# A change to a kernel

A Trainium2 kernel in raw Bass. Each change is traced through the code before it is run; then its result is given, and at the end why.

## The inputs

From the reference program:

~~~python
D_MODEL = 1024
BATCH = 1
SEQ = 512
DEPTH = 2
DEC_BATCH = 1
DEC_SEQ = 64
PAST_LEN = 128
CHUNK = 64
N_A = DEPTH // 2
N_B = DEPTH - N_A
RET_HEADS = 4
RET_DK = D_MODEL // RET_HEADS
RET_DV = 2 * RET_DK
RET_V = RET_HEADS * RET_DV
FOX_HEADS = 16
FOX_DH = D_MODEL // FOX_HEADS
FOX_W = FOX_HEADS * FOX_DH
D_FF = 2816
Q_BLOCK = 128
ROPE_BASE = 10000.0
EPS = 1e-6
kernel_name = "yoco_retention_fox_macaron_stream"
_drawn_inputs = setup_inputs
def setup_inputs(seed: int = 0) -> dict:
    key = jax.random.key(seed)
    ks = jax.random.split(key, 24)
    nrm = lambda k, shape, scale: jax.random.normal(k, shape, jnp.float32) * scale
    gain = lambda k, shape: 1.0 + 0.05 * jax.random.normal(k, shape, jnp.float32)
    return {
        'x_prompt': nrm(ks[0], (BATCH, SEQ, D_MODEL), 1.0),
        'x_sample': nrm(ks[1], (DEC_BATCH, DEC_SEQ, D_MODEL), 1.0),
        'state_ret': nrm(ks[2], (N_A, DEC_BATCH, RET_HEADS, RET_DK, RET_DV), 0.1),
        'cache_k': nrm(ks[3], (DEC_BATCH, PAST_LEN, FOX_HEADS, FOX_DH), 1.0),
        'cache_v': nrm(ks[4], (DEC_BATCH, PAST_LEN, FOX_HEADS, FOX_DH), 1.0),
        'cache_logf': jax.nn.log_sigmoid(3.0 + nrm(ks[5], (DEC_BATCH, PAST_LEN, FOX_HEADS), 1.0)),
        'ffn1_g': gain(ks[6], (DEPTH, D_MODEL)),
        'ffn1_w_in': nrm(ks[7], (DEPTH, D_MODEL, 2 * D_FF), D_MODEL ** -0.5),
        'ffn1_w_out': nrm(ks[8], (DEPTH, D_FF, D_MODEL), D_FF ** -0.5),
        'mix_g': gain(ks[9], (DEPTH, D_MODEL)),
        'ffn2_g': gain(ks[10], (DEPTH, D_MODEL)),
        'ffn2_w_in': nrm(ks[11], (DEPTH, D_MODEL, 2 * D_FF), D_MODEL ** -0.5),
        'ffn2_w_out': nrm(ks[12], (DEPTH, D_FF, D_MODEL), D_FF ** -0.5),
        'ret_w_in': nrm(ks[13], (N_A, D_MODEL, 2 * D_MODEL + 2 * RET_V), D_MODEL ** -0.5),
        'ret_gn_g': gain(ks[14], (N_A, RET_V)),
        'ret_w_out': nrm(ks[15], (N_A, RET_V, D_MODEL), RET_V ** -0.5),
        'kv_g': gain(ks[16], (D_MODEL,)),
        'fox_w_kvf': nrm(ks[17], (D_MODEL, 2 * FOX_W + FOX_HEADS), D_MODEL ** -0.5),
        'fox_b_f': jnp.linspace(1.0, 5.0, FOX_HEADS, dtype=jnp.float32) + nrm(ks[18], (FOX_HEADS,), 0.1),
        'fox_w_q': nrm(ks[19], (N_B, D_MODEL, FOX_W), D_MODEL ** -0.5),
        'fox_w_out': nrm(ks[20], (N_B, FOX_W, D_MODEL), FOX_W ** -0.5),
        'final_g': gain(ks[21], (D_MODEL,)),
    }
def setup_inputs(seed=0):
    import zlib
    import numpy as np
    out = dict(_drawn_inputs(seed))
    spreads = {}
    factors = {'state_ret': 6.378, 'cache_logf': 4.347}
    for name, (base, spread) in spreads.items():
        noise = np.random.default_rng([zlib.crc32(name.encode()), seed]).standard_normal(out[name].shape)
        drawn = base * np.exp(spread * noise) if base else spread * noise
        out[name] = __import__('jax').numpy.asarray(drawn.astype(out[name].dtype))
    for name, factor in factors.items():
        out[name] = (out[name] * factor).astype(out[name].dtype)
    return out
~~~

## The kernel

This version passes the check below. Parts that the changes do not touch are left out, as marked.

~~~python
from contextlib import ExitStack
import numpy as np
import concourse.bass as bass
from concourse import mybir
F32 = mybir.dt.float32
F32R = mybir.dt.float32r
BF16 = mybir.dt.bfloat16
I32 = mybir.dt.int32
ALU = mybir.AluOpType
ACT = mybir.ActivationFunctionType
AX_X = mybir.AxisListType.X
P = 128
D = 1024
KD = D // P
TP, TS = 512, 64
T = TP + TS
TA = T // 2
CUTS = ((0, TA), (TA, T))
PAST = 128
FF = 2816
KF = FF // P
# ... lines 22 to 25 left out
CHUNK = 64
FOX_HEADS = 16
PAIRS = FOX_HEADS // 2
EPS = 1e-6
RAW, SPLIT = 4, 2
DEEP = 4
# ... lines 32 to 41 stand in the diff
BANK = [0, 2, 1, 0, 3, 2, 3]
SUMS = [S1, DIF, S2, S4]
TT = 5
ROWS = [P, P, P, P, TS]
KEYS = [128 * (i + 1) for i in range(4)]
SOFF = [0, 128, 384, 768]
# ... lines 48 to 50 left out
S_PLACE = ({3: (2, 0), 2: (3, 0), 0: (3, 384), 1: (6, 0)}, {3: (4, 0), 2: (5, 0), 0: (5, 384), 1: (7, 0)})
# ... lines 52 to 56 left out
PT_PLACE = (((2, 0), (3, 0), (6, 0)), ((4, 0), (5, 0), (6, 256)))
# ... lines 58 to 60 left out
S_BANK_RET = [5, 7, 4, 6, 5]
# ... lines 62 to 101 left out
def encoder(nc, A, O):
    sections, group0 = [], {}
    def ffn_sections(name):
        for part, (j0, n) in enumerate(FF_PARTS):
# ... lines 106 to 115 left out
    for n, (name, units, kt) in enumerate(sections):
# ... lines 117 to 120 left out
        at += units
    opening = {group0[name, part]: first[f"{name}_out{part}"] for name, part in group0}
    closing = {first[f"{name}_out{part}"]: group0[name, part] + FF_PARTS[part][1] for name, part in group0}
    plain, sums, apart = [[(kind, q) for q in range(n)] for kind, n in (("plain", KD), ("sums", QUADS), ("apart", QUADS))]
    x_order = [plain + sums, plain + sums, sums + plain,
               plain[:5] + sums[:1] + plain[5:6] + sums[1:3] + plain[6:] + sums[3:]]
    x_at = {}
    for n, order in enumerate(x_order):
# ... lines 129 to 142 stand in the diff
            comes(g, (S1, G12) if g > a0 else ())
            for a in more:
                comes(a, (G11, DIF))
            comes(g, (U22,))
            for a in more:
                comes(a, (S2,))
            comes(g, (S4,))
# ... lines 150 to 164 left out
    with ExitStack() as ctx:
# ... lines 166 to 176 left out
        xh = sb("fixed", "xh", [P, KD, T], F32R)
        xl = sb("fixed", "xl", [P, KD, T], F32R)
        raw = sb("fixed", "raw", [P, RAW, KD, P])
        wh = sb("fixed", "wh", [P, 4 * RING, P], F32R)
        wl = sb("fixed", "wl", [P, 4 * RING, P], F32R)
# ... lines 182 to 186 left out
        rstd = sb("fixed", "rstd", [P, T])
        nv, ny, nt = [sb("fixed", n, [P, TT]) for n in ("nv", "ny", "nt")]
        place["sums"] = place["fixed"]
        dg = sb("fixed", "dg", [P, T])
# ... lines 191 to 195 left out
        ones = sb("fixed", "ones", [P, P])
# ... lines 197 to 206 left out
        acth = sb("ffn", "acth", [P, KD, T], F32R)
        actl = sb("ffn", "actl", [P, KD, T], F32R)
        place["tail"] = place["ffn"]
        u2, u4 = [sb("ffn", n, [P, 2, TA]) for n in ("u2", "u4")]
        place["entry"] = place["ffn"]
        gate = sb("ffn", "gate", [P, 2, T])
# ... lines 213 to 215 left out
        up = sb("ffn", "up", [P, 2, T])
        mix = sb("ffn", "mix", [P, 2, 3, TA])
        xmh = sb("ffn", "xmh", [P, QUADS, 3, TA], F32R)
        xml = sb("ffn", "xml", [P, QUADS, 3, TA], F32R)
# ... lines 220 to 291 left out
        ps = ctx.enter_context(nc.psum_tensor("ps", [P, 8, 512], F32))
        def unit_psum(s, ring=2):
            return pair_psum(2 * (s % ring))
        def pair_psum(bank):
            end = 512 * (bank + 1)
            return ps[:, :, :].rearrange("p b c -> p (b c)")[:, end - TA:end - TA + T]
# ... lines 298 to 304 left out
        factor_ready = [sem(f"factor_ready_{n}") for n in names]
        made = [sem(f"made_{n}") for n in names]
        seeded1 = sem("seeded1")
        seeded2 = sem("seeded2")
        pair_hi_ready = sem("pair_hi_ready")
        pair_lo_ready = sem("pair_lo_ready")
        pair_done = sem("pair_done")
        u2_ready = sem("u2_ready")
        u4_ready = sem("u4_ready")
        late_ready = sem("late_ready")
        prod_ready = sem("prod_ready")
        up_ready = sem("up_ready")
        scaled_ready = sem("scaled_ready")
        mixed = sem("mixed")
        xfhi_ready = sem("xfhi_ready")
        xfactor_ready = sem("xfactor_ready")
        hi_ready = sem("hi_ready")
        lo_ready = sem("lo_ready")
        unit_done = sem("unit_done")
        taken = sem("taken")
# ... lines 325 to 345 left out
        diag_ready = sem("diag_ready")
        spread = sem("spread")
        rstd_ready = sem("rstd_ready")
        silu_ready = sem("silu_ready")
        gate_ready = sem("gate_ready")
# ... lines 351 to 434 left out
        def slot(w, s, kt):
            return w[:, KD * (s % SPLIT):KD * (s % SPLIT) + kt, :]
# ... lines 437 to 465 left out
        def apart(eng):
# ... lines 467 to 475 left out
        def _(sp):
            def load(u, s, src, kt):
                g = closing.get(u - u % 4, None) if isinstance(u, int) else None
                if g is not None:
                    sp.wait_ge(factor_ready[U22 if u % 2 else G12], done(g - 2 + u % 4 // 2))
                else:
                    sp.wait_ge(lo_ready, u - RAW + 1)
                sp.dma_start(raw[:, s % RAW, 0:kt, :], src).then_inc(raw_ready[s % RAW], 16)
# ... lines 484 to 493 stand in the diff
            def tiles_of(w):
                return w.rearrange("(k p) (j n) -> j p k n", p=P, n=P)
            def ffn(w_in, w_out, name):
                w_in, w_out = tiles_of(w_in), tiles_of(w_out)
                for part, (j0, n) in enumerate(FF_PARTS):
                    g0, u1 = group0[name, part], first[f"{name}_out{part}"]
                    for i in range(n):
                        for row in range(2):
                            if g0 + i >= 2:
                                load_pair(g0 + i, row, w_in[j0 + i + KF * row])
                    for j in range(KD):
                        load(u1 + j, j, w_out[j][:, j0:j0 + n, :], n)
# ... lines 506 to 509 left out
            def x_quarter(n):
                c = slice(256 * n, 256 * n + 256)
                sp.dma_start(xtok[:, 0:4, c], A["x_prompt"][0].rearrange("(i p) d -> p i d", p=P)[:, :, c]).then_inc(x_in[n], 16)
                sp.dma_start(xtok[0:TS, 4, c], A["x_sample"][0][:, c]).then_inc(x_in[n], 16)
            first_w = tiles_of(A["ffn1_w_in"][0])
            sp.dma_start(const[:, C_ID:C_ID + P], A["tables"][:, C_ID:C_ID + P]).then_inc(ident_in, 16)
# ... lines 516 to 523 left out
            sp.dma_start(const[:, 0:C_ID], A["tables"][:, 0:C_ID]).then_inc(const_in, 16)
            sp.dma_start(const[:, C_TRI:C_ALL], A["tables"][:, C_TRI:C_ALL]).then_inc(const_in, 16)
# ... lines 526 to 569 left out
            def values(t):
# ... lines 571 to 573 left out
                sp.dma_start(vp[:, b, 5, :], old_values[t]).then_inc(got, 16)
            keys(0)
            sp.dma_start(ckp[:, :, :], A["cache_k"][0].rearrange("n (t e) d -> n t (e d)", e=2)).then_inc(ck_in, 16)
# ... lines 577 to 580 left out
            for t in range(PAIRS):
# ... lines 582 to 585 left out
                if 0 < t < PAIRS - 1:
                    sp.wait_ge(av_done, 2 * t)
                    values(t + 1)
                if t + 2 < PAIRS:
                    sp.wait_ge(qk_done, 7 * t + 7)
                    sp.wait_ge(max_ready, 9 * t + 9)
# ... lines 592 to 595 left out
            for n, t in enumerate(TAIL_ORDER):
                sp.wait_ge(*((y_dve, TAIL_DVE.index(t) + 1) if t in TAIL_DVE else (y_act, TAIL_ACT.index(t) + 1)))
                out = O["y_prompt"][0, P * t:P * t + P, :] if t < 4 else O["y_sample"][0]
                sp.dma_start(out, ytok[0:ROWS[t], t, :]).then_inc(y_stored, 16)
            sp.wait_ge(y_stored, 16 * TT)
        def split_hi(act, u, q, s, kt):
            act.wait_ge(raw_ready[s], 16 * q + 16)
            g = closing.get(u - u % 4, None) if isinstance(u, int) and u % 4 < SPLIT else None
            if g is not None:
                act.wait_ge(made[G12 if u % 4 == 0 else S4], done(g - 1))
            else:
                act.wait_ge(unit_done, u - SPLIT + 1)
            nc.scalar.copy(slot(wh, s, kt), raw[:, s, 0:kt, :]).then_inc(hi_ready, 1)
        def split_lo(dve, u, q, s, kt):
            dve.wait_ge(hi_ready, u + 1)
# ... lines 611 to 623 stand in the diff
                act.wait_ge(pair_in[(2 * g + (i == U22)) % RAW], 16 * (g // 2 + 1))
            nc.scalar.copy(entry(wh, i), source(g, i)).then_inc(fhi_ready, 1)
        def factor_lo(dve, g, i):
            dve.wait_ge(fhi_ready, fhi_at[g, i])
            nc.vector.tensor_tensor(entry(wl, i), source(g, i), entry(wh, i).bitcast(F32), ALU.subtract) \
                .then_inc(factor_ready[i], 1)
        def weight_sums(dve, g, which):
            a11, a12, a21, a22 = [quarter(g, row, col) for row in range(2) for col in range(2)]
            s1, s3, s2, s4 = [ws[:, n, :, :] for n in range(4)]
            for i in which:
# ... lines 634 to 657 stand in the diff
                weight_sums(dve, g, SUMS)
            for i in LEAD[which]:
                factor_lo(dve, g, i)
        def lead_hi(act, g, which):
            for i in LEAD[which]:
                factor_hi(act, g, i)
# ... lines 664 to 689 left out
        def _(act):
# ... lines 691 to 695 left out
            def square(norm, j):
                if j == 0 and norm:
                    act.wait_ge(msum_ready, norm)
                if j >= 3:
                    act.wait_ge(sq_added, added_at(norm, j - 2))
                nc.scalar.activation(squares_in(norm, j)[:, :], h[:, j, :], ACT.Square).then_inc(squared, 1)
            def first_gain(n):
                return (G_FFN1, G_FFN2)[n % 2] + KD * (n // 2)
            def gain_of(n, j):
                return gains[:, first_gain(n) + j:first_gain(n) + j + 1]
            def x_plain(n, j):
                if n == 3 and j >= APART:
# ... lines 708 to 714 stand in the diff
                if q >= 2:
                    act.wait_ge(mixed, mixed_at(n, "sums", q - 2))
                nc.scalar.activation(scaled_x[:, q % 2, :], h[:, q, TA:T], ACT.Copy, scale=gain_of(n, q)) \
                    .then_inc(scaled_ready, 1)
            def x_sums(n, q):
                act.wait_ge(mixed, mixed_at(n, "sums", q))
                nc.scalar.copy(xmh[:, q, :, :], mix[:, q % 2, :, :]).then_inc(xfhi_ready, 1)
            def diagonals(norm):
                act.wait_ge(newton, 12 * norm - 1)
                for t in range(TT):
# ... lines 725 to 759 stand in the diff
                    def activated(g):
                        act.wait_ge(prod_ready, g + 1)
                        nc.scalar.copy(acth[:, g - g0, :], up[:, g % 2, :]).then_inc(act_hi, 1)
                    def gated(g):
                        act.wait_ge(gate_ready, g + 1)
                        nc.scalar.activation(gate[:, g % 2, :], gate[:, g % 2, :], ACT.Silu).then_inc(silu_ready, 1)
                    def bank(g, i):
                        return ps[:, 4 * (g % 2) + BANK[i], 0:TA]
                    def summed(g):
                        act.wait_ge(made[S1], done(g))
# ... lines 770 to 776 stand in the diff
                            summed(g - 1)
                            factor_hi(act, g, S1)
                        if g > a0 or part:
                            act.wait_ge(made[G11], done(g))
                            if g >= 2:
                                act.wait_ge(gate_ready, g - 1)
                            nc.scalar.copy(bank(g, S2), bank(g, G11)).then_inc(seeded1, 1)
                        if g > a0:
# ... lines 785 to 793 left out
                        if g > a0 or part:
                            act.wait_ge(made[S2], done(g))
                            if g >= 2:
                                act.wait_ge(up_ready, g - 1)
                            nc.scalar.copy(bank(g, S1), bank(g, S2)).then_inc(seeded2, 1)
                            nc.scalar.copy(u2[:, g % 2, :], bank(g, S2)).then_inc(u2_ready, 1)
# ... lines 800 to 810 left out
                    def take_out(i, s):
                        if part == LAST and gain is not None:
                            act.wait_ge(taken, u1 + 4 * i + s + 1)
# ... lines 814 to 1007 left out
            def copy_third(t, e):
                bank, c0 = PT_PLACE[e][2]
# ... lines 1010 to 1071 left out
        def _(dve):
            n_x, n_norm, n_newton = [0], [0], [0]
# ... lines 1074 to 1093 left out
            def x_mix(n, q):
# ... lines 1095 to 1104 left out
                nc.vector.scalar_tensor_tensor(m[:, 2, :], o[:, 0:TA], gain_of(n, QUADS + q), m[:, 1, :],
                                               ALU.mult, ALU.subtract).then_inc(mixed, 1)
            def x_sums(n, q):
                dve.wait_ge(xfhi_ready, x_at[n, "sums", q])
                nc.vector.tensor_tensor(xml[:, q, :, :], mix[:, q % 2, :, :], xmh[:, q, :, :].bitcast(F32),
                                        ALU.subtract).then_inc(xfactor_ready, 1)
            def token_rstd(bank=4, diagonals=True):
                n_norm[0] += 1
                early = n_norm[0] == 1
                if early:
                    dve.wait_ge(ssx_ready, TT)
                else:
                    dve.wait_ge(msum_ready, n_norm[0] - 1)
                def step(instruction):
                    n_newton[0] += 1
                    instruction.then_inc(newton, 1)
                    dve.wait_ge(newton, n_newton[0])
                if early:
                    step(nc.vector.tensor_scalar(nv[:, :], ssx[:, :], 1.0 / D, EPS, ALU.mult, ALU.add))
                else:
                    nc.vector.tensor_scalar(nv[0:TS, 4:5], ps[0:TS, bank, 4:5], 1.0 / D, EPS, ALU.mult, ALU.add).then_inc(newton, 1)
                    n_newton[0] += 1
                    step(nc.vector.tensor_scalar(nv[:, 0:4], ps[:, bank, 0:4], 1.0 / D, EPS, ALU.mult, ALU.add))
                step(nc.vector.tensor_scalar(ny[:, :].bitcast(I32), nv[:, :].bitcast(I32), -0.5, RSQRT_SEED,
                                             ALU.mult, ALU.add))
                for _ in range(3):
                    step(nc.vector.tensor_tensor(nt[:, :], ny[:, :], ny[:, :], ALU.mult))
                    step(nc.vector.scalar_tensor_tensor(nt[:, :], nt[:, :], -0.5, nv[:, :], ALU.mult, ALU.mult))
                    step(nc.vector.scalar_tensor_tensor(ny[:, :], nt[:, :], 1.5, ny[:, :], ALU.add, ALU.mult))
                for t in range(TT if diagonals else 0):
                    nc.vector.tensor_scalar(dg[:, P * t:P * t + ROWS[t]], ident[:, 0:ROWS[t]], ny[:, t:t + 1], None, ALU.mult) \
                        .then_inc(diag_ready, 1)
            def take_rstd(bank=4):
                dve.wait_ge(spread, n_norm[0])
                nc.vector.tensor_copy(rstd[:, :], pair_psum(bank)).then_inc(rstd_ready, 1)
                dve.wait_ge(rstd_ready, n_norm[0])
            def take_rstd_apart():
                dve.wait_ge(spread, n_norm[0])
# ... lines 1143 to 1148 stand in the diff
            n_scaled = [0]
            def take_scaled(u, s, j, gain, ring, held=up):
                dve.wait_ge(unit_done, u + 1)
                if n_scaled[0] >= 2:
                    dve.wait_ge(taken, u - 1)
                y = held[:, n_scaled[0] % 2, :]
                n_scaled[0] += 1
                nc.vector.scalar_tensor_tensor(y, unit_psum(s, ring), 0.5, rstd[:, :], ALU.mult, ALU.mult).then_inc(scaled, 1)
                dve.wait_ge(scaled, n_scaled[0])
                nc.vector.tensor_tensor(h[:, j, :], h[:, j, :], y, ALU.add).then_inc(taken, 1)
                if gain is not None:
                    x_tile(j, gain)
            def take_h(u, s, j, scale, gain, ring=2):
                dve.wait_ge(unit_done, u + 1)
                nc.vector.scalar_tensor_tensor(h[:, j, :], unit_psum(s, ring), scale, h[:, j, :],
                                               ALU.mult, ALU.add).then_inc(taken, 1)
                if gain is not None:
                    x_tile(j, gain)
            def add_square(norm, j):
                dve.wait_ge(squared, squared_at(norm, j))
                if j > 1:
                    dve.wait_ge(sq_added, added_at(norm, j - 1))
                add = nc.vector.tensor_tensor(ssq[:, :], ssq[:, :], squares_in(norm, j)[:, :], ALU.add)
                add.then_inc(sq_added, 1)
            def take_last(u, j, s):
                take_scaled(u, s, j, None, 2, y7)
                dve.wait_ge(taken, u + 1)
                if j == KD - 1:
                    nc.vector.tensor_tensor(sq7[:, :], h[:, j, :], h[:, j, :], ALU.mult).then_inc(sq7_ready, 1)
                if j >= 2:
                    dve.wait_ge(yt_done, j - 1)
# ... lines 1180 to 1202 stand in the diff
                    weight_sums(dve, g, (S1, DIF, S2))
                    factor_lo(dve, g, G11)
                    for q in pairs:
                        x_sums(n, q)
                    factor_lo(dve, g, DIF)
                    if roots is not None:
                        roots()
# ... lines 1210 to 1226 stand in the diff
                    def bank(g, i):
                        return ps[:, 4 * (g % 2) + BANK[i], 0:TA]
                    def late(g):
                        dve.wait_ge(made[DIF], done(g))
                        dve.wait_ge(u4_ready, done(g))
                        if g >= 2:
                            dve.wait_ge(act_ready, g - 1)
                        nc.vector.tensor_tensor(up[:, g % 2, TA:T], bank(g, DIF), u4[:, g % 2, :], ALU.add) \
                            .then_inc(late_ready, 1)
                    def early(g):
                        dve.wait_ge(made[U22], done(g))
                        dve.wait_ge(u2_ready, done(g))
                        nc.vector.tensor_tensor(up[:, g % 2, 0:TA], bank(g, U22), u2[:, g % 2, :], ALU.add) \
                            .then_inc(up_ready, 1)
                    def gates(g):
                        dve.wait_ge(made[G12], done(g))
                        dve.wait_ge(made[S4], done(g))
                        if g >= 2:
                            dve.wait_ge(prod_ready, g - 1)
                        b = 4 * (g % 2)
                        nc.vector.tensor_tensor(gate[:, g % 2, :].rearrange("p (a t) -> p a t", a=2), ps[:, b:b + 4:3, 0:TA],
                                                rstd[:, :].rearrange("p (a t) -> p a t", a=2), ALU.mult).then_inc(gate_ready, 1)
                    def gated(g):
                        dve.wait_ge(silu_ready, g + 1)
                        dve.wait_ge(up_ready, g + 1)
                        nc.vector.tensor_tensor(up[:, g % 2, :], up[:, g % 2, :], gate[:, g % 2, :], ALU.mult) \
                            .then_inc(prod_ready, 1)
                    def activated(g):
# ... lines 1255 to 1261 stand in the diff
                            late(g - 1)
                            factor_lo(dve, g, S1)
                        if more:
                            weight_sums(dve, g + 1, (S1, DIF))
                        if g > a0:
                            factor_lo(dve, g, G12)
                        if more:
                            factor_lo(dve, g + 1, G11)
# ... lines 1270 to 1295 left out
                    def take_out(i, s):
# ... lines 1297 to 1301 left out
                        if part == LAST:
                            norm = {"ffn1_0": 0, "ffn2_0": 2, "ffn1_1": 3}[name]
# ... lines 1304 to 1342 left out
            def head(hd):
# ... lines 1344 to 1461 left out
                for t in range(TT):
                    o = otok[0:ROWS[t], t, :]
                    nc.vector.tensor_scalar(o, o, mv[0:ROWS[t], t, 0:1], gy[0:ROWS[t], t:t + 1],
                                            ALU.subtract, ALU.mult).then_inc(on_ready, 1)
# ... lines 1466 to 1488 left out
            for n in range(KD):
# ... lines 1490 to 1492 left out
                if n == KD - 1:
                    pair_lo(dve, 1, 0)
                take_h(u, n, n, 1.0, None, DEEP)
                if n:
                    x_plain(1, n - 1)
                if n > 1:
                    add_square(1, n - 1)
            x_plain(1, KD - 1)
            pair_lo(dve, 1, 1)
# ... lines 1502 to 1508 stand in the diff
            n_gate = [1]
            def step(instruction):
                n_gate[0] += 1
                instruction.then_inc(gate_step, 1)
                dve.wait_ge(gate_step, n_gate[0])
            def gate_rows():
                dve.wait_ge(f_done, 1)
                step(nc.vector.tensor_tensor(lz[:, :], pair_psum(6)[0:FOX_HEADS, :], rstd[0:FOX_HEADS, :],
# ... lines 1517 to 1597 left out
            def max_heads(t):
                dve.wait_ge(keys_in[t % 2], 16 * KEY_LOADS * (t // 2 + 1))
                for e, i in MAX_ORDER:
                    dve.wait_ge(qk_done, 7 * t + S_SCORED[e][i])
                    bank, c0 = S_PLACE[e][i]
# ... lines 1603 to 1786 left out
        def _(pe):
            def product(out, terms, start, stop):
                for n, (w, x) in enumerate(terms):
                    for a, z in CUTS:
                        mm = nc.tensor.matmul(out[:, a:z], w, x[:, a:z],
                                              start=start and n == 0, stop=stop and n == len(terms) - 1)
                return mm
            def tile(m, k):
                return m(k) if callable(m) else m[:, k, :]
            def unit(u, s, kt, mh, ml, before_block=None, ring=2, behind=None, release=None):
# ... lines 1797 to 1808 left out
                mm.then_inc(unit_done, 1)
            n_x, n_norm, n_act = [0], [1], [0]
# ... lines 1811 to 1814 left out
            def sum_partitions(bank=4):
                n_norm[0] += 1
                pe.wait_ge(sq_added, (KD - 1) * (n_norm[0] - 1))
                for t in range(TT):
                    mm = nc.tensor.matmul(ps[0:ROWS[t], bank, t:t + 1], ssq[:, P * t:P * t + ROWS[t]], ones[:, 0:1],
                                          start=True, stop=True)
                mm.then_inc(msum_ready, 1)
            def spread_rstd(k, bank=4):
                if k == SPREAD_AT:
                    pe.wait_ge(diag_ready, TT * n_norm[0])
                    for a, z in CUTS:
                        mm = nc.tensor.matmul(pair_psum(bank)[:, a:z], ones[:, :], dg[:, a:z], start=True, stop=True)
                    mm.then_inc(spread, 1)
            def spread_apart(g):
                pe.wait_ge(up_ready, g + 1)
                pe.wait_ge(diag_ready, TT * n_norm[0])
                nc.tensor.matmul(ps[:, 2, 0:TS], ones[:, :], dg[:, TP:T], start=True, stop=True)
                nc.tensor.matmul(ps[:, 7, :], ones[:, :], dg[:, 0:TP], start=True, stop=True).then_inc(spread, 1)
            def factor_block(b, i, q):
                out = ps[:, 4 * b + BANK[i], 0:TA]
                e = 4 * ENTRY[i] + q
                begins = i in (G11, DIF)
                terms = ((wl[:, e, :], x_factor(True, i, q)), (wh[:, e, :], x_factor(False, i, q)),
                         (wh[:, e, :], x_factor(True, i, q)))
                for m, (w, x) in enumerate(terms):
                    mm = nc.tensor.matmul(out, w, x, start=begins and q == 0 and m == 0, stop=q == QUADS - 1 and m == 2,
                                          skip_group_check=not begins)
# ... lines 1842 to 1859 stand in the diff
                    factor_block(b, i, q)
# ... lines 1861 to 1878 stand in the diff
                        midway()
            def factors(name, part, norm=False, turn=None, midway=None):
# ... lines 1881 to 1902 stand in the diff
                    block_product(n, g0 + groups - 1, 1, i)
            def settled(name, part, u):
                g = group0[name, part] + FF_PARTS[part][1]
                if u < 4:
                    pe.wait_ge(gate_ready, g - 1 + u // 2)
                    pe.wait_ge(up_ready, g - 1 + u // 2)
            def units(name, mh, ml, arrives, before_unit):
# ... lines 1910 to 1913 left out
            def last_out(name, n0, n):
                u0 = first[name]
                def turn(j):
# ... lines 1917 to 1931 left out
                pe.wait_ge(taken, u0 + KD)
# ... lines 1933 to 1938 left out
            def ffn(name, norm=True, arrives=None, midway=None):
                for part, (j0, n) in enumerate(FF_PARTS):
                    factors(name, part, norm and part == 0, arrives if part == 0 else None, midway if part == 0 else None)
                    n0 = n_act[0]
                    n_act[0] += n
                    if name == "ffn2_1" and part == LAST:
                        last_out(f"{name}_out{part}", n0, n)
                    else:
                        units(f"{name}_out{part}", acth, actl, lambda k: pe.wait_ge(act_ready, n0 + k + 1),
                              lambda j: settled(name, part, j))
# ... lines 1949 to 1972 left out
            def head(hd):
# ... lines 1974 to 1999 left out
                def scores(t):
                    bank = S_BANK_RET[t]
# ... lines 2002 to 2082 left out
                fill(7)
                turned(2)
                turned(3)
                if hd == HEADS - 1:
                    for n in range(KD):
# ... lines 2088 to 2094 stand in the diff
                    pe.wait_ge(kvtok_ready, 2 * (n - 1))
                for t in range(TT):
                    r = ROWS[t]
                    out = ps[:, 4 + 2 * (s % 2), P * t:P * t + P] if t < 4 else ps[0:TS, 5 + 2 * (s % 2), 0:P]
                    mm = nc.tensor.transpose(out, kvt[:, s % 2, P * t:P * t + r], ident)
# ... lines 2100 to 2164 left out
            def scores(t):
# ... lines 2166 to 2172 left out
                for order, masks in zip(S_ORDER, MASK_ORDER):
                    for e, i in order:
                        r = slice(TS * e, TS * e + TS)
                        bank, c0 = S_PLACE[e][i]
                        nc.tensor.matmul(ps[:, bank, c0:c0 + KEYS[i]], qT[r, t % 4, P * i:P * i + P], kTp[r, b, 0:KEYS[i]],
                                         start=True, stop=False)
                    for e, i in masks:
                        bank, c0 = S_PLACE[e][i]
# ... lines 2181 to 2194 left out
            def turn_weights(t, e):
                pe.wait_ge(p_ready, 3 * t + e + 1)
                for n, blocks_n in enumerate(PT_BLOCKS):
                    bank, c0 = PT_PLACE[e][n]
# ... lines 2199 to 2295 left out
~~~

## The check

Each version is built for the chip and then run in the instruction-level simulator with its race detector on. The run must end, and the outputs must be finite and agree with the reference within bounds. A version can fail by a data race, a semaphore race, a deadlock, NaN or inf, wrong values, a read of memory that it has not written, or a refusal by the build. The simulator fills memory that was never written with NaN and refuses most reads of bytes that still belong to an earlier tile. The race detector takes semaphore waits and drains, with what follows from them, as order. Queue order serves between TensorE's matmuls and transposes, except in the row-tile case below; on another engine it does not order a compute instruction's write after an earlier compute instruction's read, whatever the distance. It also counts as data races, when nothing orders them, two engines on one PSUM bank and 32-partition quadrant, reads included; two matmuls from different row tiles of one tiling mode into one bank and quadrant; and two Pool instructions in which different Q7 cores both read or both write the same 16 partitions, the cores being counted from each operand's start partition. A wait on an engine's compute instruction covers its earlier compute instructions. Most reads of SBUF or PSUM bytes last written under another tensor's name are refused, padding included.

## Change 1, to the kernel above

~~~diff
--- before.py
+++ after.py
@@ -32,10 +32,13 @@
 SPREAD_AT = 6
 TAIL_STEPS = 13
 X_SLOTS = (2, 3, 1)
+WIDE = ((0, 0, 224), (2, 224, 448), (4, 448, 576))
 FFNS = ("ffn1_0", "ffn2_0", "ffn1_1", "ffn2_1")
 QUADS = KD // 2
 G11, DIF, S2, G12, S1, U22, S4 = range(7)
 FACTORS = 7
+PLAIN = (2, 2, 1, 1)
+PAIR0 = [sum(PLAIN[:n]) for n in range(len(PLAIN) + 1)]
 OPEN_ORDER = ((G11, G12, S2, DIF, S1),) * 2 + ((G11, DIF, S2, G12, S1),) * 2
 ENTRY = [4, 5, 6, 0, 1, 2, 3]
 RING = 7
@@ -129,14 +132,15 @@
         for kind, q in order + apart:
             x_at[n, kind, q] = len(x_at) + 1
     def done(g):
-        return g - g // KF
+        n, r = divmod(g, KF)
+        return g + 1 - PAIR0[n] - min(r + 1, PLAIN[n])
     fhi_at = {}
     def comes(g, products):
         for i in products:
             fhi_at[g, i] = len(fhi_at) + 1
     for (name, part), g0 in group0.items():
         last = g0 + FF_PARTS[part][1] - 1
-        a0 = g0 + (part == 0)
+        a0 = g0 + (PLAIN[FFNS.index(name)] if part == 0 else 0)
         comes(a0, OPEN_ORDER[FFNS.index(name)] if part == 0 else OPEN_ORDER[-1])
         for g in range(a0, last + 1):
             more = (g + 1,) if g < last else ()
@@ -484,10 +488,11 @@
             def load_pair(g, row, src):
                 s = (2 * g + row) % RAW
                 units = next((opening[a] for a in (g, g - 1) if a in opening), None)
-                if units is None and (g - 2) % KF:
+                n, r = divmod(g - 2, KF)
+                if units is None and r >= PLAIN[n]:
                     sp.wait_ge(factor_ready[U22 if row else G12], done(g - 2))
                 elif units is None:
-                    sp.wait_ge(pair_lo_ready, 2 * (g // KF) + row + 1)
+                    sp.wait_ge(pair_lo_ready, 2 * (PAIR0[n] + r) + row + 1)
                 elif units:
                     sp.wait_ge(lo_ready, units - RAW + s + 1)
                 sp.dma_start(raw[:, s, :, :], src).then_inc(pair_in[s], 16)
@@ -611,13 +616,17 @@
             nc.vector.tensor_tensor(slot(wl, s, kt), raw[:, s, 0:kt, :], slot(wh, s, kt).bitcast(F32),
                                     ALU.subtract).then_inc(lo_ready, 1)
         def factor_hi(act, g, i):
-            first_of_all, units = g % KF == 1, opening.get(g - (g % KF == 1))
-            if g > 1:
+            n, r = divmod(g, KF)
+            first_of_all = r == PLAIN[n]
+            units = opening.get(g - r if first_of_all else g)
+            if done(g - 1):
                 act.wait_ge(made[i], done(g - 1))
             if units and (i < G12 or not first_of_all):
                 act.wait_ge(unit_done, units - (KD - 1 if i < G12 else 1 if i < U22 else 0))
-            if first_of_all and i >= G12:
-                act.wait_ge(pair_done, 2 * (g // KF) + (1 if i < U22 else 2))
+            if first_of_all and PLAIN[n] == 1 and i >= G12:
+                act.wait_ge(pair_done, 2 * PAIR0[n] + (1 if i < U22 else 2))
+            if first_of_all and PLAIN[n] == 2 and i != S2:
+                act.wait_ge(pair_done, 2 * PAIR0[n] + (3 if i < G12 else 4))
             if i in SUMS:
                 act.wait_ge(sums_ready, sums_at(g, i))
             else:
@@ -634,24 +643,28 @@
                 if i == S1:
                     dve.wait_ge(pair_in[(2 * g) % RAW], 16 * (g // 2 + 1))
                     dve.wait_ge(pair_in[(2 * g + 1) % RAW], 16 * (g // 2 + 1))
-                if g > 1:
+                if done(g - 1):
                     dve.wait_ge(factor_ready[i], done(g - 1))
                 if i in (S2, S4):
                     dve.wait_ge(sums_ready, sums_at(g, i) - (2 if i == S2 else 1))
                 out, in0, in1, op = {S1: (s1, a21, a22, ALU.add), DIF: (s3, a11, a21, ALU.subtract),
                                      S2: (s2, s1, a11, ALU.subtract), S4: (s4, a12, s2, ALU.subtract)}[i]
                 nc.vector.tensor_tensor(out, in0, in1, op).then_inc(sums_ready, 1)
-        def pair_hi(act, n, row):
-            g, units = KF * n, opening[KF * n]
+        def pair_slot(w, row, pair):
+            return w[:, 2 * KD:3 * KD, :] if pair and row == 0 else slot(w, 0 if pair else row, KD)
+        def pair_hi(act, n, row, pair=0):
+            g, units = KF * n + pair, opening[KF * n]
             if units:
-                act.wait_ge(unit_done, units - 1 + row)
+                act.wait_ge(unit_done, units - (1 if pair else 1 - row))
+            if pair and row:
+                act.wait_ge(pair_done, 2 * PAIR0[n] + 1)
             act.wait_ge(pair_in[(2 * g + row) % RAW], 16 * (g // 2 + 1))
-            nc.scalar.copy(slot(wh, row, KD), raw[:, (2 * g + row) % RAW, :, :]).then_inc(pair_hi_ready, 1)
-        def pair_lo(dve, n, row):
-            g = KF * n
-            dve.wait_ge(pair_hi_ready, 2 * n + row + 1)
-            nc.vector.tensor_tensor(slot(wl, row, KD), raw[:, (2 * g + row) % RAW, :, :], slot(wh, row, KD).bitcast(F32),
-                                    ALU.subtract).then_inc(pair_lo_ready, 1)
+            nc.scalar.copy(pair_slot(wh, row, pair), raw[:, (2 * g + row) % RAW, :, :]).then_inc(pair_hi_ready, 1)
+        def pair_lo(dve, n, row, pair=0):
+            g = KF * n + pair
+            dve.wait_ge(pair_hi_ready, 2 * (PAIR0[n] + pair) + row + 1)
+            nc.vector.tensor_tensor(pair_slot(wl, row, pair), raw[:, (2 * g + row) % RAW, :, :],
+                                    pair_slot(wh, row, pair).bitcast(F32), ALU.subtract).then_inc(pair_lo_ready, 1)
         LEAD = ((G11, DIF), (S2,), (G12, S1))
         def lead_lo(dve, g, which):
             if which == 0:
@@ -708,7 +721,7 @@
                     act.wait_ge(unit_done, first["fox_out"] + KD)
                 nc.scalar.activation(xh[:, j, :], h[:, j, :], ACT.Copy, scale=gain_of(n, j)).then_inc(xfhi_ready, 1)
             def x_apart(n, q):
-                act.wait_ge(pair_done, 2 * n + 2)
+                act.wait_ge(pair_done, 2 * PAIR0[n + 1])
                 act.wait_ge(mixed, mixed_at(n, "apart", q))
                 nc.scalar.activation(xh[:, q, TA:T], apart_x[:, q % 2, :], ACT.Copy, scale=gain_of(n, q)).then_inc(xfhi_ready, 1)
             def x_scaled(n, q):
@@ -725,35 +738,41 @@
                     nc.scalar.activation(dg[:, P * t:P * t + ROWS[t]], ident[:, 0:ROWS[t]], ACT.Copy, scale=ny[:, t:t + 1]) \
                         .then_inc(diag_ready, 1)
             def enter(n, pairs, norm=None, between=lambda at: None):
-                g = KF * n + 1
-                late = len(pairs) == QUADS
-                if not late:
+                g = KF * n + PLAIN[n]
+                b = 4 * (g % 2)
+                if PLAIN[n] == 1:
                     factor_hi(act, g, G11)
                 for q in pairs:
                     between(q)
-                    if late and q == 1:
-                        factor_hi(act, g, G11)
-                    if late and q == 3:
-                        factor_hi(act, g, G12)
+                    if PLAIN[n] == 2 and 0 < q < 3:
+                        pair_hi(act, n, q - 1, 1)
                     x_sums(n, q)
                     if q + 2 < QUADS:
                         x_scaled(n, q + 2)
-                for i in (S2, DIF, S1) if late else OPEN_ORDER[n][1:]:
-                    factor_hi(act, g, i)
-                act.wait_ge(pair_done, 2 * n + 2)
+                if PLAIN[n] == 1:
+                    for i in OPEN_ORDER[n][1:]:
+                        factor_hi(act, g, i)
+                act.wait_ge(pair_done, 2 * PAIR0[n] + 2)
                 nc.scalar.copy(up[:, 0, :], pair_psum(2)).then_inc(up_ready, 1)
+                if PLAIN[n] == 2:
+                    diagonals(norm)
+                    act.wait_ge(gate_ready, g - 1)
+                    nc.scalar.activation(gate[:, 0, :], gate[:, 0, :], ACT.Silu).then_inc(silu_ready, 1)
+                    for i in OPEN_ORDER[n]:
+                        factor_hi(act, g, i)
+                    act.wait_ge(pair_done, 2 * PAIR0[n + 1])
+                    nc.scalar.copy(up[:, 1, :], pair_psum(6)).then_inc(up_ready, 1)
                 act.wait_ge(made[G11], done(g))
-                nc.scalar.copy(ps[:, 4 + BANK[S2], 0:TA], ps[:, 4 + BANK[G11], 0:TA]).then_inc(seeded1, 1)
-                if norm is not None:
+                nc.scalar.copy(ps[:, b + BANK[S2], 0:TA], ps[:, b + BANK[G11], 0:TA]).then_inc(seeded1, 1)
+                if norm is not None and PLAIN[n] == 1:
                     diagonals(norm)
                 for q in range(QUADS):
                     x_apart(n, q)
                 act.wait_ge(made[S2], done(g))
                 act.wait_ge(rstd_ready, rstds[FFNS[n]])
-                if g > 1:
-                    act.wait_ge(up_ready, g - 1)
-                nc.scalar.copy(ps[:, 4 + BANK[S1], 0:TA], ps[:, 4 + BANK[S2], 0:TA]).then_inc(seeded2, 1)
-                nc.scalar.copy(u2[:, g % 2, :], ps[:, 4 + BANK[S2], 0:TA]).then_inc(u2_ready, 1)
+                act.wait_ge(up_ready, g - 1)
+                nc.scalar.copy(ps[:, b + BANK[S1], 0:TA], ps[:, b + BANK[S2], 0:TA]).then_inc(seeded2, 1)
+                nc.scalar.copy(u2[:, g % 2, :], ps[:, b + BANK[S2], 0:TA]).then_inc(u2_ready, 1)
             def ffn(name, gain, entry=None):
                 for part, (j0, n) in enumerate(FF_PARTS):
                     g0, u1 = group0[name, part], first[f"{name}_out{part}"]
@@ -770,7 +789,7 @@
                         if done(g) > 2:
                             act.wait_ge(late_ready, done(g) - 2)
                         nc.scalar.copy(u4[:, g % 2, :], bank(g, S1)).then_inc(u4_ready, 1)
-                    a0 = g0 + (part == 0)
+                    a0 = g0 + (PLAIN[FFNS.index(name)] if part == 0 else 0)
                     for g in range(a0, g0 + n):
                         more = g < g0 + n - 1
                         if g > a0:
@@ -1143,6 +1162,12 @@
                 nc.vector.tensor_copy(rstd[:, TP:T], ps[:, 2, 0:TS])
                 nc.vector.tensor_copy(rstd[:, 0:TP], ps[:, 7, :]).then_inc(rstd_ready, 1)
                 dve.wait_ge(rstd_ready, n_norm[0])
+            def take_rstd_wide():
+                dve.wait_ge(spread, n_norm[0])
+                for bank, a, z in WIDE:
+                    copy = nc.vector.tensor_copy(rstd[:, a:z], ps[:, bank, 0:z - a])
+                copy.then_inc(rstd_ready, 1)
+                dve.wait_ge(rstd_ready, n_norm[0])
             def make_rstd():
                 token_rstd()
                 take_rstd()
@@ -1180,23 +1205,29 @@
                 nc.vector.tensor_scalar(yT[:, j % 2, :], h[:, j, :], gains[:, G_FIN + j:G_FIN + j + 1], None, ALU.mult) \
                     .then_inc(y_ready, 1)
             def enter(n, pairs, roots=None):
-                g = KF * n + 1
-                if len(pairs) == QUADS:
+                g = KF * n + PLAIN[n]
+                if PLAIN[n] == 2:
                     x_mix(n, 0)
-                    weight_sums(dve, g, (S1, DIF, S2))
                     x_mix(n, 1)
                     x_sums(n, 0)
-                    factor_lo(dve, g, G11)
+                    pair_lo(dve, n, 0, 1)
                     x_mix(n, 2)
                     x_sums(n, 1)
-                    weight_sums(dve, g, (S4,))
-                    factor_lo(dve, g, G12)
+                    weight_sums(dve, g, (S1, DIF, S2))
+                    roots()
+                    pair_lo(dve, n, 1, 1)
                     x_mix(n, 3)
                     x_sums(n, 2)
-                    factor_lo(dve, g, S2)
+                    weight_sums(dve, g, (S4,))
                     x_sums(n, 3)
-                    factor_lo(dve, g, DIF)
-                    roots()
+                    take_rstd_wide()
+                    nc.vector.tensor_tensor(gate[:, 0, :], pair_psum(0), rstd[:, :], ALU.mult).then_inc(gate_ready, 1)
+                    factor_lo(dve, g, G11)
+                    dve.wait_ge(silu_ready, g - 1)
+                    dve.wait_ge(up_ready, g - 1)
+                    nc.vector.tensor_tensor(up[:, 0, :], up[:, 0, :], gate[:, 0, :], ALU.mult).then_inc(prod_ready, 1)
+                    for i in OPEN_ORDER[n][1:]:
+                        factor_lo(dve, g, i)
                 else:
                     for q in pairs:
                         x_mix(n, q)
@@ -1210,17 +1241,20 @@
                     factor_lo(dve, g, S2)
                     weight_sums(dve, g, (S4,))
                     factor_lo(dve, g, G12)
-                factor_lo(dve, g, S1)
-                if roots is not None:
-                    take_rstd_apart()
+                    factor_lo(dve, g, S1)
+                    if roots is not None:
+                        take_rstd_apart()
                 x_apart(n, 0)
                 x_apart(n, 1)
                 for q in range(QUADS):
                     x_apart_lo(n, q)
                     if q + 2 < QUADS:
                         x_apart(n, q + 2)
-                dve.wait_ge(pair_done, 2 * n + 1)
-                nc.vector.tensor_tensor(gate[:, 0, :], pair_psum(0), rstd[:, :], ALU.mult).then_inc(gate_ready, 1)
+                dve.wait_ge(pair_done, 2 * PAIR0[n + 1] - 1)
+                held, pair = gate[:, PLAIN[n] - 1, :], pair_psum(4 * (PLAIN[n] - 1))
+                if PLAIN[n] == 2:
+                    dve.wait_ge(xfactor_ready, x_at[n, "apart", QUADS - 1])
+                nc.vector.tensor_tensor(held, pair, rstd[:, :], ALU.mult).then_inc(gate_ready, 1)
             def ffn(name, gain, entry=None):
                 for part, (j0, n) in enumerate(FF_PARTS):
                     g0, u1 = group0[name, part], first[f"{name}_out{part}"]
@@ -1255,7 +1289,7 @@
                         dve.wait_ge(act_hi, g + 1)
                         nc.vector.tensor_tensor(actl[:, g - g0, :], up[:, g % 2, :], acth[:, g - g0, :].bitcast(F32),
                                                 ALU.subtract).then_inc(act_ready, 1)
-                    a0 = g0 + (part == 0)
+                    a0 = g0 + (PLAIN[FFNS.index(name)] if part == 0 else 0)
                     for g in range(a0, g0 + n):
                         more = g < g0 + n - 1
                         if g > a0:
@@ -1502,7 +1536,7 @@
             add_square(1, KD - 1)
             dve.wait_ge(sn_stored, 16 * HEADS)
             dve.wait_ge(unit_done, RET_O[HEADS - 1] + 1)
-            enter(1, range(QUADS), lambda: token_rstd(7, False))
+            enter(1, range(QUADS), lambda: token_rstd(6, False))
             ffn("ffn2_0", G_KV)
             nc.vector.memset(fwp[:, :, :], 0.0).then_inc(fwp_ready, 1)
             nc.vector.memset(zt[:, :], 0.0).then_inc(gate_step, 1)
@@ -1842,18 +1876,18 @@
                 if q == QUADS - 1:
                     mm.then_inc(made[i], 1)
             def block_product(n, g, b, i, arrives=False):
-                pe.wait_ge(factor_ready[i], g - n)
+                pe.wait_ge(factor_ready[i], g + 1 - PAIR0[n + 1])
                 if not (isinstance(g, int) and g < 2):
                     if i == G11:
                         pe.wait_ge(gate_ready, g - 1)
                     if i == DIF:
                         pe.wait_ge(up_ready, g - 1)
                 if i == S2 or i == G12 and arrives:
-                    pe.wait_ge(seeded1, g - n)
+                    pe.wait_ge(seeded1, g + 1 - PAIR0[n + 1])
                 if i == S1:
-                    pe.wait_ge(seeded2, g - n)
+                    pe.wait_ge(seeded2, g + 1 - PAIR0[n + 1])
                 if i in (U22, S4):
-                    pe.wait_ge(late_ready, g - n)
+                    pe.wait_ge(late_ready, g + 1 - PAIR0[n + 1])
                 for q in range(QUADS):
                     if arrives:
                         pe.wait_ge(xfactor_ready, x_factor_at(n, i, q))
@@ -1861,18 +1895,24 @@
             def group(n, g, b):
                 for i, before in ((G11, 0), (DIF, 0), (U22, 1), (S2, 0), (S4, 1), (S1, 0), (G12, 0)):
                     block_product(n, g - before, 1 - b if before else b, i)
-            def plain_pair(n, units, norm, turn, midway):
+            def spread_wide(g):
+                pe.wait_ge(up_ready, g + 1)
+                pe.wait_ge(diag_ready, TT * n_norm[0])
+                for bank, a, z in WIDE:
+                    mm = nc.tensor.matmul(ps[:, bank, 0:z - a], ones[:, :], dg[:, a:z], start=True, stop=True)
+                mm.then_inc(spread, 1)
+            def plain_pair(n, units, turn, midway, pair=0):
                 for row in range(2):
                     if units:
-                        pe.wait_ge(taken, units if n == 2 and row else units - 1)
-                    pe.wait_ge(pair_lo_ready, 2 * n + row + 1)
+                        pe.wait_ge(taken, units if (n == 2 or pair) and row else units - 1)
+                    pe.wait_ge(pair_lo_ready, 2 * (PAIR0[n] + pair) + row + 1)
                     for k in range(KD):
-                        if row == 0:
+                        if row == 0 and pair == 0:
                             if turn is not None:
                                 turn(k)
                             pe.wait_ge(xfactor_ready, x_at[n, "plain", k])
-                        e = KD * row + k
-                        mm = product(pair_psum(2 * row), ((wl[:, e, :], xh[:, k, :]), (wh[:, e, :], xl[:, k, :]),
+                        e = (2 * KD if pair and row == 0 else KD * row if pair == 0 else 0) + k
+                        mm = product(pair_psum(4 * pair + 2 * row), ((wl[:, e, :], xh[:, k, :]), (wh[:, e, :], xl[:, k, :]),
                                                           (wh[:, e, :], xh[:, k, :])), k == 0, k == KD - 1)
                     mm.then_inc(pair_done, 1)
                     if row == 0 and midway is not None:
@@ -1881,22 +1921,27 @@
                 n, g0, groups = FFNS.index(name), group0[name, part], FF_PARTS[part][1]
                 units = opening[g0]
                 if part == 0:
-                    plain_pair(n, units, norm, turn, midway)
+                    plain_pair(n, units, turn, midway)
+                    if PLAIN[n] == 2:
+                        plain_pair(n, units, None, lambda: spread_wide(g0), 1)
                     if name == "ffn1_1":
                         pe.wait_ge(kvtok_ready, 4 * KD)
-                    for bank in {"ffn1_0": (5,), "ffn1_1": (5, 7)}.get(name, ()):
+                    for bank in {"ffn1_1": (5, 7)}.get(name, ()):
                         nc.tensor.matmul(ps[:, bank, 0:TA], xh[:, 0, 0:P], xh[:, 0, 0:TA], start=True, stop=True)
+                    a0 = g0 + PLAIN[n]
                     for i in OPEN_ORDER[n]:
-                        block_product(n, g0 + 1, 1, i, True)
-                        if i == (DIF if n < 2 else S2) and norm:
+                        block_product(n, a0, a0 % 2, i, True)
+                        if i == S2 and norm and PLAIN[n] == 1:
                             spread_apart(g0)
+                    if PLAIN[n] == 2:
+                        group(n, a0 + 1, 1)
                 else:
                     pe.wait_ge(taken, units - 2)
                     for i in (G11, DIF, S2, G12, S1):
                         block_product(n, g0, 0, i)
                     pe.wait_ge(taken, units)
                     group(n, g0 + 1, 1)
-                with pe.Fori(1, groups // 2) as a:
+                with pe.Fori(1 + (part == 0 and PLAIN[n] == 2), groups // 2) as a:
                     for b in range(2):
                         group(n, g0 + 2 * a + b, b)
                 for i in (U22, S4):
@@ -2088,7 +2133,7 @@
                         output(n, hd)
             for hd in range(HEADS):
                 head(hd)
-            ffn("ffn2_0", midway=lambda: sum_partitions(7))
+            ffn("ffn2_0", midway=lambda: sum_partitions(6))
             def by_token(n, s):
                 pe.wait_ge(taken, first["k"] + n + 1)
                 if not (isinstance(n, int) and n < 2):
~~~

### Trace

1. Hunks in diff order.
 - Constants: `WIDE`, `PLAIN=(2,2,1,1)`, `PAIR0=[0,2,4,5,6]`; `done`, `a0` generalised.
 - `load_pair`: waits on `pair_lo_ready`/`factor_ready`, raw slots.
 - `factor_hi`, `weight_sums`: conditions on `done(g-1)`, `pair_done`.
 - `pair_slot`, `pair_hi`, `pair_lo`: a second plain pair in wh/wl.
 - ACT `x_apart`, `enter`: reordered; Silu of group 0, `up[:,1]` copy.
 - DVE `take_rstd_wide`, `enter`: rstd from banks 0, 2, 4; the product of group 0 moved here; gate slot 1.
 - `token_rstd(6)`, `sum_partitions(6)`: statistics bank 7 becomes 6.
 - PE: factor counts, `spread_wide`, `plain_pair` with `pair`, bank-5 dummy dropped for ffn1_0, loop start.

2. Counts. `done(2)` = 3-0-min(3,2) = 1; `done(0)` = `done(1)` = 0; `done(21)` = 20; `done(22)` = 23-2-1 = 20; `done(24)` = 25-2-2 = 21; `done(45)` = 46-4-1 = 41. PE's `g + 1 - PAIR0[n + 1]` gives 1, 21 and 41 for g = 2, 24, 45. The two forms agree, and nothing is skipped at a boundary.

3. Raw slots. g=2 loads slots 0,1: r=0<2, waits `pair_lo_ready` 1 and 2. g=3: r=1, waits 3 and 4. g=4: r=2, waits `factor_ready` 1. g=24: waits 5, 6. g=46: r=0<1, waits 9, 10, the n=2 pair. `pair_lo` waits `2*(PAIR0+pair)+row+1` on hi with the same indices.

4. Does the second pair overwrite live weights? Pair 1 row 0 takes entries 16-23, row 1 takes 0-7. PE reads `2*KD+k` and `k`, matching. Row 1's hi copy waits `pair_done` 1 (pair 0 row 0 finished with 0-7); wl follows through `pair_hi_ready`. Output units use only 0-15, and `unit_done` covers earlier PE reads of 16-23. Group 2 factors: G11 is 16-19, DIF 20-23, waiting `pair_done` 3; G12 0-3 and S1 4-7 wait 4; S2 is 24-27, unused by pairs. U22 and S4 (8-15) also come later than 4. All entries have their wait.

5. PSUM of the pairs. `pair_psum(0)` is bank 0 columns 224-511 and bank 1 columns 0-287; then 2/3, 4/5, 6/7 alike. `WIDE` needs bank 0 columns 0-223, bank 2 0-223, bank 4 0-127: no overlap with held data. `start=True` there clears bits of banks 0, 2 and 4; the Trainium skill's PSUM page says the bits are cleared and unwritten bytes stay readable, so the pair result in bank 0 survives for the gate product.

6. Bank conflicts round the spread. ACT's read of banks 2,3 precedes `spread_wide` through `up_ready` g0+1. Pair 1 row 0 is finished on the same queue. DVE reads banks 0, 2, 4 while PE runs row 1 in 6, 7. PE then returns to bank 0 with G11 of g=2, which waits `gate_ready` 1: that increment follows `take_rstd_wide` and the gate read. DIF in bank 2 comes after G11 on PE for n=0,1. No pair is left unordered.

7. Does an accumulation on a seed lose its bits after the dummy for bank 5 is dropped? S2 goes to banks 1/5 and S1 to 3/7 without start. The second cut of each pair product writes columns 0-287 of banks 1, 3, 5, 7 and sets those bits, exactly TA columns. Banks 0, 2, 4, 6 begin with start at G11 and DIF. The seed is therefore added on both parities.

8. Group 1 takeover. DVE reads `pair_psum(4)` after `pair_done` 3; group 3's G11 in bank 4 waits `gate_ready` 2, and the seed into bank 5 too. ACT copies banks 6,7 after `pair_done` 4; DIF of g=3 in bank 6 and the seed into bank 7 wait `up_ready` 2. Ordered.

9. Statistics in bank 6 (n=1). `sum_partitions(6)` follows pair 0 row 0 and waits `sq_added` 7, after unit 7 (banks 6,7) was taken and squared. The rstd chain reads bank 6 in `roots()`; pair 1 row 1 writes bank 6 only after `pair_lo(dve, n, 1, 1)`, issued after `roots()`, whose steps wait `newton`. Row 1 also waits `taken` for all units. Closed.

10. Deadlock in `enter`, n=0. ACT: x_sums 0, pair_hi row 0, x_sums 1, pair_hi row 1 (`pair_done` 1), x_sums 2, 3, `pair_done` 2, copy, diagonals, `gate_ready` 1, Silu, factors. DVE: mixes 0,1, x_sums 0, pair_lo, mix 2, x_sums 1, sums of g=2, roots, pair_lo, mix 3, x_sums 2, 3, then spread. PE's spread needs `up_ready` 1 and the diagonals, both before ACT's gate wait. DVE's gate needs the spread; Silu needs the gate; DVE factor G11 needs ACT factor G11, which needs `pair_done` 3. PE row 1 needs nothing later. If `between(3)` completes ssx, ACT reaches it with only mix 2, already issued before `roots()`. No cycle.

11. Shared semaphore `up_ready`: ACT increments twice, then DVE's `early(2)` waits `u2_ready`, which ACT posts afterwards. The increments are ordered. `silu_ready` stays with ACT and `prod_ready` with DVE; both count 22 per FFN.

12. Buffers. `gate[:,0]` is written after x_sums 3, which waited on ACT after mix 3. `gate[:,1]` waits for the last apart `xfactor_ready`, covering a view of it as `apart_x`. `up[:,1]` is written after `pair_done` 4. `rstd` is rewritten after `spread`, which follows newton. `x_apart` overwrites xh only after `pair_done` 4, all plain reads. `gates(2)` waits `prod_ready` 1, supplied in `enter`.

13. Is group 0's activation still issued? `activated(g)` calls and their guard are left out. `late(2)` waits `act_ready` 1, and an activation two groups behind meets that at iteration 2; a guard tied to a0 could miss it. The call sites of `enter(0, ...)` with norm are left out too. PE loop: groups 2 and 3 are peeled and the loop starts at a=2, g0+4; for n=2 it starts at 1. Consistent.

14. The printed waits close every suspicion. The riskiest new access is `take_rstd_wide` with the gate read from banks 0, 2, 4; it is closed by `gate_ready` g-1 before G11 and by `up_ready` in `spread_wide`. What remains is unseen loop guards, so a pass is forecast.

Verdict before the run: it passes the check (chance of passing: 77 in 100).

### Result

The version passed the check. It also gave the right result on a Trainium2 chip.

## Why change 1 passed

A near version failed with a data race:

~~~text
RaceCondition: Single-core race (core 0)
WRITE(gate_82) without proper synchronization with prior op READ(apart_x_84) which is DVE instruction #67, but this WRITE is only synchronized with DVE instructions through #66.
[cut]
~~~

From that version to this one:

~~~diff
--- before.py
+++ after.py
@@ -1253,4 +1253,6 @@
                 dve.wait_ge(pair_done, 2 * PAIR0[n + 1] - 1)
                 held, pair = gate[:, PLAIN[n] - 1, :], pair_psum(4 * (PLAIN[n] - 1))
+                if PLAIN[n] == 2:
+                    dve.wait_ge(xfactor_ready, x_at[n, "apart", QUADS - 1])
                 nc.vector.tensor_tensor(held, pair, rstd[:, :], ALU.mult).then_inc(gate_ready, 1)
             def ffn(name, gain, entry=None):
~~~

The riskiest place is the end of DVE's `enter` for an FFN with two plain pairs. The product of group 1 goes to `held`, which is `gate[:, PLAIN[n] - 1, :]`, slot 1. The near version's message shows that this memory also holds `apart_x`: `WRITE(gate_82)` met `READ(apart_x_84)`, DVE instruction #67, and was ordered only through #66. The declaration of `apart_x` is left out, so the overlap comes from the message.

Both accesses are on the Vector engine. By the check's stated rule, queue order outside TensorE does not order a write after an earlier read. The wait `pair_done` with `2 * PAIR0[n + 1] - 1` is for PE's matmuls and does not cover DVE's last reads.

The line that differs, `dve.wait_ge(xfactor_ready, x_at[n, "apart", QUADS - 1])`, waits for the last apart factor, so every apart read before it is covered. Read #67 is likely the one in the last but one `x_apart_lo(n, q)`, whose body is left out. With the old `gate[:, 0, :]`, still used where `PLAIN[n]` is 1, no such wait is printed. The other takeovers hold by `gate_ready` and `up_ready` at `g - 1`. Whether the near version would fail on a chip was not run.

The trace in hindsight. The forecast was right. Step 12 decided it: "`gate[:,1]` waits for the last apart `xfactor_ready`", the line that the near version lacked. Its "a view of it as `apart_x`" rested on a left-out declaration; the message confirms the overlap.

Step 9 is likely false in "waits `sq_added` 7". The wait is `(KD - 1) * (n_norm[0] - 1)`, and these squares are `add_square(1, ...)`, with norm 0 summed before them from `ffn1_0`. PE's count starts at 1, so it stands at 3 and the wait is 14; the earlier call is left out. Its ordering conclusion stands.

Step 13 rested on left-out guards for `activated` and call sites of `enter`; the pass settles that doubt for the simulator, and the right chip result fits it.

To carry over. When a product moves to another slot of a buffer that a second name overlays, check that the same Vector engine's last read under that name is covered by a semaphore wait before the write, since the check does not take that queue as ordering a write after an earlier read.
